# A change to a kernel

A Trainium2 kernel in raw Bass. Each change is traced through the code before it is run; then its result is given, and at the end why.

## The inputs

From the reference program:

~~~python
D_MODEL = 1024
BATCH = 1
SEQ = 512
DEPTH = 2
HEAD_DIM = 64
N_HEADS_DIL = 6
N_HEADS_DSA = 4
N_HEADS_MLA = 6
MIX_WIDTH = (N_HEADS_DIL + N_HEADS_DSA + N_HEADS_MLA) * HEAD_DIM
DILATIONS = ((128, 1), (512, 4), (2048, 16))
IDX_HEADS = 8
IDX_DIM = 64
DSA_TOPK = 256
Q_BLOCK = 128
MLA_Q_RANK = 256
MLA_KV_RANK = 128
MLA_NOPE = 64
MLA_ROPE = 32
MLA_V = 64
ROPE_THETA = 10000.0
N_BUCKETS = 32
MAX_DISTANCE = 2048
N_BIAS_HEADS = N_HEADS_DIL + N_HEADS_DSA
N_EXPERTS = 64
TOP_K = 8
EXPERT_FF = 256
SHARED_FF = 256
ROUTED_SCALE = 2.5
MOE_BLOCK = 128
DN_ALPHA = (2 * DEPTH) ** 0.25
DN_BETA = (8 * DEPTH) ** -0.25
LN_EPS = 1e-5
RMS_EPS = 1e-6
IN_SIZES = (
    N_HEADS_DIL * HEAD_DIM, N_HEADS_DIL * HEAD_DIM, N_HEADS_DIL * HEAD_DIM,
    N_HEADS_DSA * HEAD_DIM, N_HEADS_DSA * HEAD_DIM, N_HEADS_DSA * HEAD_DIM,
    IDX_HEADS * IDX_DIM, IDX_DIM, IDX_HEADS,
    MLA_Q_RANK, MLA_KV_RANK, MLA_ROPE,
)
VALUE_SEGMENTS = (2, 5)
IN_WIDTH = sum(IN_SIZES)
~~~

The reference program's inputs, by name, type and shape:

~~~text
x: float32 [1, 512, 1024]
positions: int32 [1, 512]
w_in: float32 [2, 1024, 2920]
mla_q_norm: float32 [2, 256]
mla_w_uq: float32 [2, 256, 576]
mla_kv_norm: float32 [2, 128]
mla_w_ukv: float32 [2, 128, 768]
w_out: float32 [2, 1024, 1024]
ln1_g: float32 [2, 1024]
ln1_b: float32 [2, 1024]
router_w: float32 [2, 1024, 64]
router_bias: float32 [2, 64]
exp_w1: float32 [2, 64, 1024, 256]
exp_w3: float32 [2, 64, 1024, 256]
exp_w2: float32 [2, 64, 256, 1024]
sh_w1: float32 [2, 1024, 256]
sh_w3: float32 [2, 1024, 256]
sh_w2: float32 [2, 256, 1024]
ln2_g: float32 [2, 1024]
ln2_b: float32 [2, 1024]
rel_bias: float32 [32, 10]
~~~

## The kernel

This version passes the check below. Parts that the changes do not touch are left out, as marked.

~~~python
import math
from contextlib import ExitStack
import numpy as np
import concourse.bass as bass
import concourse.mybir as mybir
from concourse.alu_op_type import AluOpType as ALU
F32 = mybir.dt.float32
I32 = mybir.dt.int32
F32R = mybir.dt.float32r
BF16 = mybir.dt.bfloat16
ACT = mybir.ActivationFunctionType
AX = mybir.AxisListType
P = 128
D, SEQ, DEPTH = 1024, 512, 2
NT = SEQ // P
KD = D // P
HD = 64
H_DIL, H_DSA, H_MLA = 6, 4, 6
DILATIONS = ((128, 1), (512, 4), (2048, 16))
H_IDX = 8
TOPK_KEYS = min(256, SEQ // 4)
RQ, RKV, NOPE, ROPE = 256, 128, 64, 32
MQ = NOPE + ROPE
# ... lines 24 to 28 left out
SCALE = HD ** -0.5
MLA_SCALE = MQ ** -0.5
NEG = -1e30
TAKEN = -3e38
CAP = 100
MAX_PASSES = -(-SEQ // CAP)
NOT_ROUTED = 4096.0
ABSENT = 8192.0
PLACES = SEQ * TOPK
# ... lines 38 to 47 left out
CHUNKS = ((C_IW, REST_WIDTH // 2), (C_IW + REST_WIDTH // 2, REST_WIDTH // 2), (C_IK, HD), (C_IQ, 256), (C_IQ + 256, 256),
# ... lines 49 to 55 left out
SPAN = P + SEQ - 1
# ... lines 57 to 61 left out
def _constants():
    k = np.arange(SPAN + 1)
    dist = SEQ - 1 - k
# ... lines 65 to 68 left out
    addend = np.concatenate([np.repeat(logcount[None], H_DIL, 0),
                             np.repeat(np.where(causal, 0.0, NEG)[None], H_DSA, 0)])
# ... lines 71 to 78 left out
    mask = np.where(p[:, None] + (SEQ - P) - np.arange(SEQ)[None] >= 0, 0.0, NEG)
# ... lines 80 to 91 left out
    at = -(-nc.sbuf_base // 32) * 32
# ... lines 93 to 100 left out
def _setup(nc, d, sb):
    with ExitStack() as ctx:
        S = _named(ctx, nc, "consts_in x_in table_in positions_in bias_psum bias_row bias_row_out flip0_in flip1_in flip2_in flip3_in flip4_in mask_in bias_turned bias_out bias_stored "
                            "angle quarter sines numbers tokens")
# ... lines 105 to 114 left out
        bias = ctx.enter_context(nc.sbuf_tensor("bias_set", [P, 10, SEQ], F32))
        flipped = ctx.enter_context(nc.sbuf_tensor("flipped", [P, 10, SEQ], F32))
        ps = ctx.enter_context(nc.psum_tensor("ps_bias", [P, 2, 512], F32))
# ... lines 118 to 120 left out
        with nc.Block() as block:
            @block.sync
            def _(sp):
# ... lines 124 to 134 left out
                for i in range(5):
                    sp.dma_start(flipped[:, 2 * i:2 * i + 2, :],
                                 bass.AP(d["bias_rows"].tensor, 2 * i * (SPAN + 1), [[1, P], [SPAN + 1, 2], [1, SEQ]])
# ... lines 138 to 156 left out
                    if h >= 4:
                        pe.wait_ge(S["bias_out"], h - 3)
                    pe.matmul(ps_f[h % 4][:], once[:, 0:P], flipped[:, h, :], start=True, stop=True
                              ).then_inc(S["bias_turned"], 1)
            @block.vector
            def _(dve):
                dve.wait_ge(S["table_in"], 48)
                for c in range(2):
                    dve.wait_ge(S["bias_psum"], c + 1)
                    dve.scalar_tensor_tensor(out=brow[:, c * half:(c + 1) * half], in0=ps[0:10, c, 0:half],
                                             scalar=1.0 / SCALE, in1=addend[:, c * half:(c + 1) * half],
                                             op0=ALU.mult, op1=ALU.add).then_inc(S["bias_row"], 1)
                dve.wait_ge(S["consts_in"], 32)
                dve.tensor_copy(sb["number"][:], once[:, P:P + CAP]).then_inc(S["numbers"], 1)
                dve.tensor_copy(sb["ones"][:], once[:, P + CAP:]).then_inc(S["numbers"], 1)
                dve.wait_ge(S["positions_in"], 32)
                parts = sb["parts"]
                token = sb["row"][:, TOKEN_AT:TOKEN_AT + NT].unsqueeze(2).to_broadcast([P, NT, NE])
                dve.tensor_copy(parts[:, :, :, IDX], token).then_inc(S["tokens"], 1)
                dve.memset(parts[:, :, :, PART - 1], 0.0).then_inc(S["tokens"], 1)
                dve.wait_ge(S["tokens"], 1)
                dve.tensor_tensor(parts[:, :, :, IDX_LOW], token, parts[:, :, :, IDX], ALU.subtract).then_inc(S["tokens"], 1)
                dve.tensor_copy(pos_f[:], pos_i[:]).then_inc(S["angle"], 1)
                dve.wait_ge(S["angle"], 1)
                for t in range(NT):
                    dve.tensor_scalar(ang[:, t, 1, :], sb["row"][:, 0:ROPE // 2], pos_f[:, t:t + 1], None,
                                      ALU.mult).then_inc(S["angle"], 1)
                sines = ang[:, :, 1, :]
                steps = 1 + NT
                def done(i):
                    nonlocal steps
                    i.then_inc(S["angle"], 1)
                    steps += 1
                    dve.wait_ge(S["angle"], steps)
                dve.wait_ge(S["angle"], steps)
                done(dve.tensor_scalar(turns[:], sines, 1.0 / (2 * math.pi), None, ALU.mult))
                done(dve.tensor_copy(turns_i[:], turns[:]))
                done(dve.tensor_copy(turns[:], turns_i[:]))
                c1 = 6.28125
                c2 = float(np.float32(round((2 * math.pi - c1) * 2 ** 21) / 2 ** 21))
                c3 = 2 * math.pi - c1 - c2
                for part in (c1, c2, c3):
                    done(dve.scalar_tensor_tensor(out=sines, in0=turns[:], scalar=-part, in1=sines,
                                                  op0=ALU.mult, op1=ALU.add))
                done(dve.tensor_scalar(ang[:, :, 0, :], sines, math.pi / 2, None, ALU.add))
                done(dve.tensor_scalar(turns[:], ang[:, :, 0, :], math.pi, -2 * math.pi, ALU.is_gt, ALU.mult))
                done(dve.tensor_tensor(ang[:, :, 0, :], ang[:, :, 0, :], turns[:], ALU.add))
                lim = 3.1415925
                dve.tensor_scalar(ang[:], ang[:], lim, -lim, ALU.min, ALU.max).then_inc(S["quarter"], 1)
            @block.scalar
            def _(act):
                act.wait_ge(S["quarter"], 1)
                act.activation(sb["rope"][:], ang[:], ACT.Sin).then_inc(S["sines"], 1)
                for h in range(10):
                    act.wait_ge(S["bias_turned"], h + 1)
                    act.copy(bias[:, h, :], ps_f[h % 4][:]).then_inc(S["bias_out"], 1)
        _restart(nc, S)
def _units():
    u = [("xT", k) for k in range(KD)]
    u += [("rest", 0, t) for t in range(NT)] + [("rest", 1, t) for t in range(NT)]
    u += [("ik",)] + [("iq", m) for m in range(4)]
    u += [("cqT", j) for j in range(2)] + [("ckvT",)]
    u += [("idx", i, g) for i in (3, 2, 1) for g in range(H_IDX)]
    u += [("mq", t, c) for t in range(NT) for c in range(2)]
    u += [("dqk", m) for m in range(6)]
    u += [("kn", h) for h in range(H_MLA)] + [("mv", t) for t in range(NT)]
    u += [("qT", h) for h in range(H_MLA)] + [("krT",)]
    u += [("dv", c, t) for c in range(2) for t in range(NT)]
    u += [("sqk", m) for m in range(4)] + [("sv", t) for t in range(NT)]
    return u
BANKS1 = 8
LOWER_AT = {(3, 8): 7, (2, 0): 8, (2, 10): 9, (1, 6): 10}
def _projections(nc, d, sb, l):
    units = _units()
    place = {x: i for i, x in enumerate(units)}
    chunk_of = {"rest": lambda x: x[1], "ik": lambda x: IK_CHUNK, "iq": lambda x: 3 + x[1] // 2,
                "dqk": lambda x: 5 + x[1] // 2, "dv": lambda x: 8 + x[1], "sqk": lambda x: 10 + x[1] // 2,
                "sv": lambda x: 12}
    last_use = {chunk_of[x[0]](x): u for u, x in enumerate(units) if x[0] in chunk_of}
    split_after = {last_use[c - 2]: c for c in range(2, len(CHUNKS))}
# ... lines 237 to 243 stand in the diff
        xT_hi = ctx.enter_context(nc.sbuf_tensor("xT_hi", [P, KD, SEQ], F32R))
        xT_lo = ctx.enter_context(nc.sbuf_tensor("xT_lo", [P, KD, SEQ], F32R))
        w_uq = ctx.enter_context(nc.sbuf_tensor("w_uq", [P, 2, H_MLA * MQ], F32))
        w_ukv = ctx.enter_context(nc.sbuf_tensor("w_ukv", [P, H_MLA, 2, HD], F32))
        g_q = ctx.enter_context(nc.sbuf_tensor("g_q", [P, 2], F32))
        g_kv = ctx.enter_context(nc.sbuf_tensor("g_kv", [P, 1], F32))
        ikT = ctx.enter_context(nc.sbuf_tensor("ikT", [P, SEQ], F32))
        rest = ctx.enter_context(nc.sbuf_tensor("rest", [P, NT, IN_WIDTH - REST0], F32))
        cqT = ctx.enter_context(nc.sbuf_tensor("cqT", [P, 2, SEQ], F32))
        ckvT = ctx.enter_context(nc.sbuf_tensor("ckvT", [P, SEQ], F32))
        q_tm = ctx.enter_context(nc.sbuf_tensor("q_tm", [P, NT, H_MLA, MQ], F32))
        iqT = q_tm[:].rearrange("p t h c -> p (t h c)")[:, 0:4 * SEQ].rearrange("p (m s) -> p m s", m=4)
        rot = ctx.enter_context(nc.sbuf_tensor("rot", [P, 2, NT, H_MLA, ROPE // 2], F32))
        kr = ctx.enter_context(nc.sbuf_tensor("kr", [P, NT, MQ], F32))
        rel = ctx.enter_context(nc.sbuf_tensor("rel", [P, 2, SEQ], F32))
        score = ctx.enter_context(nc.sbuf_tensor("score", [P, PEN_COLUMNS], F32))
        top8 = ctx.enter_context(nc.sbuf_tensor("top8", [P, 8], F32))
        ms = ctx.enter_context(nc.sbuf_tensor("ms", [P, 2, NT], F32))
        ps = [ctx.enter_context(nc.psum_tensor(f"pp{i}", [P, 512], F32)) for i in range(BANKS1)]
        x_sb = sb["x"]
        junk = score
        ident = sb["square"][:, 0:P]
        iw = lambda i, g: rest[:, i, g:g + 1]
        cq = rest[:, :, C_CQ - REST0:C_CKV - REST0]
        ckv = rest[:, :, C_CKV - REST0:C_KR - REST0]
        kraw = rest[:, :, C_KR - REST0:IN_WIDTH - REST0]
        cos, sin = sb["rope"][:, :, 0, :], sb["rope"][:, :, 1, :]
        with nc.Block() as block:
            @block.sync
            def _(sp):
                w = d["w_in"][bass.ds(l, 1)].rearrange("o (p k) c -> p (o k) c", k=KD)
                def chunk(c):
                    if c:
                        sp.wait_ge(S["w_lo"], c)
                    c0, n = CHUNKS[c]
                    sp.dma_start(wbuf[:, :, 0:n], w[:, :, c0:c0 + n]).then_inc(S["w_in"], 16)
                chunk(0)
                sp.dma_start(g_q[:], d["mla_q_norm"][bass.ds(l, 1)].rearrange("o (j p) -> p (o j)", p=P), allow_slow_non_contiguous=True).then_inc(S["small_in"], 16)
                sp.dma_start(g_kv[:], d["mla_kv_norm"][bass.ds(l, 1)].rearrange("o (j p) -> p (o j)", p=P), allow_slow_non_contiguous=True).then_inc(S["small_in"], 16)
                sp.dma_start(w_uq[:], d["mla_w_uq"][bass.ds(l, 1)].rearrange("o (j p) c -> p (o j) c", p=P)).then_inc(S["small_in"], 16)
                sp.dma_start(w_ukv[:].rearrange("p h a c -> p (h a c)"),
                             d["mla_w_ukv"][bass.ds(l, 1)].rearrange("o p c -> p (o c)")).then_inc(S["small_in"], 16)
                for c in range(1, len(CHUNKS)):
                    chunk(c)
            @block.tensor
            def _(pe):
                waited = set()
                for u, x in enumerate(units):
                    kind = x[0]
                    out = ps[u % BANKS1]
                    if u >= BANKS1:
                        pe.wait_ge(S["unit_out"], u - BANKS1 + 1)
                    if kind in chunk_of and chunk_of[kind](x) not in waited:
                        c = chunk_of[kind](x)
                        waited.add(c)
                        pe.wait_ge(S["w_lo"], c + 1)
                        wc_hi, wc_lo = w_hi[:, c % 2], w_lo[:, c % 2]
                    if x == ("rest", 0, 0):
                        pe.wait_ge(S["unit_out"], KD)
                        pe.wait_ge(S["xT_lo"], KD)
                    if kind == "xT":
                        for t in range(NT):
                            mm = pe.transpose(out[:, t * P:(t + 1) * P], x_sb[:, t, x[1]::KD], ident)
                    elif kind in ("rest", "dv", "sv"):
                        t = x[-1]
                        n = CHUNKS[c][1]
                        rows = slice(t * P, (t + 1) * P)
                        for k in range(KD):
                            pe.matmul(out[:, 0:n], xT_hi[:, k, rows], wc_hi[:, k, 0:n], start=(k == 0), stop=False)
                            pe.matmul(out[:, 0:n], xT_hi[:, k, rows], wc_lo[:, k, 0:n], start=False, stop=False)
                            mm = pe.matmul(out[:, 0:n], xT_lo[:, k, rows], wc_hi[:, k, 0:n],
                                           start=False, stop=(k == KD - 1))
                    elif kind in ("ik", "iq", "dqk", "sqk"):
                        m = x[1] % 2 if kind != "ik" else 0
                        cols = slice(m * P, (m + 1) * P)
                        for k in range(KD):
                            pe.matmul(out[:, :], wc_hi[:, k, cols], xT_hi[:, k, :], start=(k == 0), stop=False)
                            pe.matmul(out[:, :], wc_hi[:, k, cols], xT_lo[:, k, :], start=False, stop=False)
                            mm = pe.matmul(out[:, :], wc_lo[:, k, cols], xT_hi[:, k, :],
                                           start=False, stop=(k == KD - 1))
                    elif kind in ("cqT", "ckvT"):
                        if x == ("cqT", 0):
                            pe.wait_ge(S["latent_ready"], 2 * NT)
                        for t in range(NT):
                            src = cq[:, t, x[1] * P:(x[1] + 1) * P] if kind == "cqT" else ckv[:, t, :]
                            mm = pe.transpose(out[:, t * P:(t + 1) * P], src, ident)
                    elif kind == "idx":
# ... lines 331 to 333 left out
                        a = HD * (g % 2)
                        mm = pe.matmul(out[:, 0:P * (i + 1)], iqT[a:a + HD, g // 2, i * P:(i + 1) * P],
                                       ikT[a:a + HD, 0:P * (i + 1)], start=True, stop=True)
                    elif kind == "mq":
# ... lines 338 to 341 left out
                        n = H_MLA * MQ // 2
# ... lines 343 to 345 left out
                    elif kind == "kn":
                        mm = pe.matmul(out[0:HD, :], w_ukv[:, x[1], 0, :], ckvT[:, :], start=True, stop=True)
                    elif kind == "mv":
                        mm = pe.matmul(out[:, 0:H_MLA * HD].rearrange("p (h c) -> p h c", c=HD),
                                       ckvT[:, x[1] * P:(x[1] + 1) * P], w_ukv[:, :, 1, :],
                                       start=True, stop=True)
                    elif kind == "qT":
                        if x[1] == 0:
                            pe.wait_ge(S["q_roped"], 2)
                        for t in range(NT):
                            mm = pe.transpose(out[0:MQ, t * P:(t + 1) * P], q_tm[:, t, x[1], :], ident)
                    elif kind == "krT":
                        pe.wait_ge(S["k_roped"], 2)
                        pe.wait_ge(S["kr_zero"], 1)
                        for t in range(NT):
                            mm = pe.transpose(out[0:MQ, t * P:(t + 1) * P], kr[:, t, :], ident)
# ... lines 362 to 369 left out
            def _(act):
# ... lines 371 to 376 left out
                for u, x in enumerate(units):
                    kind = x[0]
                    src = ps[u % BANKS1]
                    act.wait_ge(S["unit_made"], u + 1)
                    if kind == "xT":
                        o = act.copy(xT_hi[:, x[1], :], src[:, :])
                    elif kind == "rest":
                        c0, n = CHUNKS[x[1]]
                        o = act.copy(rest[:, x[2], c0 - REST0:c0 - REST0 + n], src[:, 0:n])
                    elif kind == "ik":
                        o = act.copy(ikT[:, :], src[:, :])
                    elif kind == "iq":
                        o = act.copy(iqT[:, x[1], :], src[:, :])
                    elif kind == "cqT":
                        if x[1] == 0:
                            act.wait_ge(S["small_in"], 64)
                        o = act.activation(cqT[:, x[1], :], src[:, :], ACT.Copy, scale=g_q[:, x[1]:x[1] + 1])
                    elif kind == "ckvT":
                        o = act.activation(ckvT[:, :], src[:, :], ACT.Copy, scale=g_kv[:, 0:1])
                    elif kind == "idx":
# ... lines 397 to 400 left out
                        o = act.activation(rel[:, n % 2, 0:w], src[:, 0:w], ACT.Relu)
                    elif kind == "mq":
                        hh = H_MLA // 2
                        o = act.copy(q_tm[:, x[1], x[2] * hh:(x[2] + 1) * hh, :].rearrange("p h c -> p (h c)"),
                                     src[:, 0:hh * MQ])
                    elif kind == "kn":
                        o = act.copy(sb["mkT"][0:HD, x[1], :], src[0:HD, :])
                    elif kind == "mv":
                        o = act.copy(sb["mv"][:, x[1], :], src[:, 0:H_MLA * HD])
                    elif kind == "qT":
                        o = act.copy(sb["mqT"][0:MQ, x[1], :], src[0:MQ, :])
                    elif kind == "krT":
                        o = act.copy(sb["mkT"][HD:MQ, :, :],
                                     src[HD:MQ, :].unsqueeze(1).to_broadcast([ROPE, H_MLA, SEQ]))
                    elif kind == "dqk":
                        o = act.copy(sb["dqkT"][:, x[1], :], src[:, :])
                    elif kind == "dv":
                        o = act.copy(sb["dv"][:, x[2], x[1] * 192:x[1] * 192 + 192], src[:, 0:192])
                    elif kind == "sqk":
                        o = act.copy(sb["sqkT"][:, x[1], :], src[:, :])
                    elif kind == "sv":
                        o = act.copy(sb["sv"][:, x[1], :], src[:, 0:256])
# ... lines 423 to 427 left out
                    if x == ("rest", 1, NT - 1):
                        act.wait_ge(S["unit_out"], u + 1)
                        for t in range(NT):
                            if t:
                                act.wait_ge(S["squares"], 2 * t)
                            act.activation(junk[:, 0:RQ], cq[:, t, :], ACT.Square,
                                           accum_out=ms[:, 0, t:t + 1]).then_inc(S["squares"], 1)
                            act.wait_ge(S["squares"], 2 * t + 1)
                            act.activation(junk[:, 0:RKV], ckv[:, t, :], ACT.Square,
                                           accum_out=ms[:, 1, t:t + 1]).then_inc(S["squares"], 1)
                        act.wait_ge(S["mean_squares"], 2)
                        act.activation(ms[:], ms[:], ACT.Sqrt).then_inc(S["root"], 1)
            @block.vector
            def _(dve):
                steps = 0
                def step(i):
                    nonlocal steps
                    i.then_inc(S["dve_step"], 1)
                    steps += 1
                    dve.wait_ge(S["dve_step"], steps)
                def lower(c):
                    dve.wait_ge(S["w_hi"], c + 1)
                    raw, hi, lo = halves(c)
                    dve.tensor_tensor(lo, raw, hi.bitcast(F32), ALU.subtract).then_inc(S["w_lo"], 1)
                dve.memset(kr[:, :, 0:HD], 0.0).then_inc(S["kr_zero"], 1)
                for k in range(KD):
                    dve.wait_ge(S["unit_out"], k + 1)
                    dve.tensor_tensor(xT_lo[:, k, :], ps[k][:], xT_hi[:, k, :].bitcast(F32), ALU.subtract
                                      ).then_inc(S["xT_lo"], 1)
                for c in range(4):
                    lower(c)
                dve.wait_ge(S["squares"], 2 * NT)
                for j, n in enumerate((RQ, RKV)):
                    dve.tensor_scalar(ms[:, j, :], ms[:, j, :], 1.0 / n, RMS_EPS, ALU.mult, ALU.add
                                      ).then_inc(S["mean_squares"], 1)
                dve.wait_ge(S["root"], 1)
                step(dve.reciprocal(ms[:], ms[:]))
                for t in range(NT):
                    dve.tensor_scalar(cq[:, t, :], cq[:, t, :], ms[:, 0, t:t + 1], None, ALU.mult
                                      ).then_inc(S["latent_ready"], 1)
                    dve.tensor_scalar(ckv[:, t, :], ckv[:, t, :], ms[:, 1, t:t + 1], None, ALU.mult
                                      ).then_inc(S["latent_ready"], 1)
                for c in range(4, 7):
                    lower(c)
                n = 0
                for i in (3, 2, 1):
                    w = P * (i + 1)
                    sc = score[:, PEN_AT[i]:PEN_AT[i] + w]
                    for g in range(H_IDX):
                        dve.wait_ge(S["unit_out"], place[("idx", i, g)] + 1)
                        if g == 0:
                            o = dve.tensor_scalar(sc, rel[:, n % 2, 0:w], iw(i, g), None, ALU.mult)
                        else:
                            dve.wait_ge(S["rel_used"], n)
                            o = dve.scalar_tensor_tensor(out=sc, in0=rel[:, n % 2, 0:w], scalar=iw(i, g),
                                                         in1=sc, op0=ALU.mult, op1=ALU.add)
                        o.then_inc(S["rel_used"], 1)
                        n += 1
                    dve.wait_ge(S["rel_used"], n)
                    diag = score[:, PEN_AT[i] + w - P:PEN_AT[i] + w]
                    step(dve.tensor_tensor(diag, diag, sb["mask"][:, SEQ - P:SEQ], ALU.add))
                for i in (3, 2, 1):
                    w = P * (i + 1)
                    sc = score[:, PEN_AT[i]:PEN_AT[i] + w]
                    for q in range(TOPK_KEYS // 8):
                        if (i, q) in LOWER_AT:
                            lower(LOWER_AT[i, q])
                        step(dve.max(top8[:], sc))
                        step(dve.match_replace(sc, top8[:], sc, TAKEN))
                    dve.tensor_scalar(sb["pen"][:, PEN_AT[i]:PEN_AT[i] + w], sc, TAKEN / 2, NEG, ALU.is_gt, ALU.mult)
                for c in range(11, len(CHUNKS)):
                    lower(c)
            @block.gpsimd
            def _(pool):
                steps = 0
                def step(i):
                    nonlocal steps
                    i.then_inc(S["pool_step"], 1)
                    steps += 1
                    pool.wait_ge(S["pool_step"], steps)
                half = ROPE // 2
                def rope(lo, hi, out_lo, out_hi, c, s, r, done):
                    step(pool.tensor_tensor(r[0], lo, s, ALU.mult))
                    step(pool.tensor_tensor(r[1], hi, s, ALU.mult))
                    step(pool.tensor_tensor(out_lo, lo, c, ALU.mult))
# ... lines 513 to 518 stand in the diff
                pool.wait_ge(S["unit_out"], place[("mq", NT - 1, 1)] + 1)
                bc = lambda a: a.unsqueeze(2).to_broadcast([P, NT, H_MLA, half])
                lo, hi = q_tm[:, :, :, NOPE:NOPE + half], q_tm[:, :, :, NOPE + half:MQ]
                pool.wait_ge(S["k_roped"], 2)
                rope(lo, hi, lo, hi, bc(cos), bc(sin), [rot[:, j] for j in range(2)], S["q_roped"])
        _restart(nc, S)
def _attention(nc, d, sb, l):
    heads = ([("mla", h) for h in range(H_MLA)] + [("dil", h) for h in range(H_DIL)]
             + [("dsa", h) for h in range(H_DSA)])
    column = {"dil": 0, "dsa": H_DIL, "mla": H_DIL + H_DSA}
# ... lines 529 to 537 stand in the diff
        probsT = ctx.enter_context(nc.sbuf_tensor("probsT", [P, NTB, SEQ], F32))
        negmax = ctx.enter_context(nc.sbuf_tensor("negmax", [P, NU], F32))
        total = ctx.enter_context(nc.sbuf_tensor("total", [P, NU], F32))
        recip = ctx.enter_context(nc.sbuf_tensor("recip", [P, NU], F32))
        dsa_bias = ctx.enter_context(nc.sbuf_tensor("dsa_bias", [P, H_DSA, PEN_COLUMNS], F32))
# ... lines 543 to 566 stand in the diff
            w = P * (i + 1)
            if kind == "mla":
                return sb["mask"][:, SEQ - w:SEQ]
            if kind == "dil" or i == 0:
                return bias[:, h + (H_DIL if kind == "dsa" else 0), SEQ - w:SEQ]
            return dsa_bias[:, h, at[i]:at[i] + w]
        with nc.Block() as block:
            @block.sync
            def _(sp):
                sp.dma_start(bias[:], d["bias_tiles"]).then_inc(S["bias_in"], 16)
                sp.dma_start(sb["w_out"][:], d["w_out"][bass.ds(l, 1)].rearrange("o (p k) c -> p (o k) c", k=KD)
                             ).then_inc(S["w_out_in"], 16)
                sp.wait_ge(S["w_out_in"], 16)
            @block.tensor
            def _(pe):
                def scores(u):
                    kind, h, i = units[u]
# ... lines 584 to 589 stand in the diff
                    kind, h, i = units[u]
                    pe.wait_ge(S["probs_out"], u + 1)
                    for j in range(i + 1):
                        mm = pe.transpose(ps_t[u % NTB][:, j * P:(j + 1) * P], probs[:, u % NP, j * P:(j + 1) * P], ident)
                    mm.then_inc(S["turned"], 1)
                def values(u):
                    kind, h, i = units[u]
                    pe.wait_ge(S["probsT_out"], u + 1)
                    n = u // NT
                    if i == 0 and n >= 2:
                        pe.wait_ge(S["head_out"], n - 1)
                    for j in range(i + 1):
                        mm = pe.matmul(ps_o[n % 2][:, i, 0:HD], probsT[:, u % NTB, j * P:(j + 1) * P],
                                       v_of(kind, h, j), start=(j == 0), stop=(j == i))
                    mm.then_inc(S["heads_made"], 1)
                scores(0)
                scores(1)
                for u in range(NU):
                    if u + 2 < NU:
                        scores(u + 2)
                    turn(u)
                    if u >= 1:
                        values(u - 1)
                values(NU - 1)
            @block.vector
            def _(dve):
                def head_out(n):
                    kind, h = heads[n]
                    dve.wait_ge(S["probs_out"], NT * (n + 1))
                    dve.reciprocal(recip[:, NT * n:NT * n + NT], total[:, NT * n:NT * n + NT]).then_inc(S["recips"], 1)
                    dve.wait_ge(S["recips"], n + 1)
                    dve.wait_ge(S["heads_made"], NT * (n + 1))
                    c = (column[kind] + h) * HD
                    dve.tensor_tensor(o_sb[:, :, c:c + HD], ps_o[n % 2][:, :, 0:HD],
                                      recip[:, NT * n:NT * n + NT].unsqueeze(2).to_broadcast([P, NT, HD]),
                                      ALU.mult).then_inc(S["head_out"], 1)
                for u, (kind, h, i) in enumerate(units):
                    w = P * (i + 1)
                    dve.wait_ge(S["scores_made"], u + 1)
                    if u >= NS:
                        dve.wait_ge(S["probs_out"], u - NS + 1)
                    if kind == "dil" and h == 0 and i == 0:
                        dve.wait_ge(S["bias_in"], 16)
                    if kind == "dsa" and i:
                        dve.wait_ge(S["pen_added"], 3 * h + i)
                    dve.tensor_tensor_reduce(neg[:, u % NS, 0:w], ps_s[u % NS][:, 0:w], bias_of(kind, h, i),
                                             -(MLA_SCALE if kind == "mla" else SCALE), 3e38, ALU.add, ALU.min,
                                             negmax[:, u:u + 1]).then_inc(S["logits_out"], 1)
                    if i == 2 and u > NT:
                        head_out(u // NT - 1)
                head_out(len(heads) - 1)
            @block.scalar
            def _(act):
                def probs_t(u):
                    w = P * (units[u][2] + 1)
                    act.wait_ge(S["turned"], u + 1)
                    if u >= NTB:
                        act.wait_ge(S["heads_made"], u - NTB + 1)
                    act.copy(probsT[:, u % NTB, 0:w], ps_t[u % NTB][:, 0:w]).then_inc(S["probsT_out"], 1)
                for u, (kind, h, i) in enumerate(units):
                    w = P * (i + 1)
                    act.wait_ge(S["logits_out"], u + 1)
                    if u >= NP:
                        act.wait_ge(S["turned"], u - NP + 1)
                    act.activation(probs[:, u % NP, 0:w], neg[:, u % NS, 0:w], ACT.Exp, bias=negmax[:, u:u + 1],
                                   scale=-1.0, accum_out=total[:, u:u + 1]).then_inc(S["probs_out"], 1)
                    if u >= 1:
                        probs_t(u - 1)
# ... lines 658 to 669 stand in the diff
    act.wait_ge(S["mean"], t + 1)
    act.activation(junk[:], r, ACT.Square, bias=st[:, 1, t:t + 1], accum_out=st[:, 2, t:t + 1]).then_inc(S["variance"], 1)
def _norm_deviation(act, S, st, t):
    act.wait_ge(S["variance_eps"], t + 1)
    act.activation(st[:, 3, t:t + 1], st[:, 3, t:t + 1], ACT.Sqrt).then_inc(S["deviation"], 1)
def _norm_mean(dve, S, st, t):
    dve.wait_ge(S["row_sum"], t + 1)
    dve.tensor_scalar(st[:, 1, t:t + 1], st[:, 0, t:t + 1], -1.0 / D, None, ALU.mult).then_inc(S["mean"], 1)
def _norm_centre(dve, S, r, st, gain, out, t):
    dve.wait_ge(S["mean"], t + 1)
    dve.scalar_tensor_tensor(out=out, in0=r, scalar=st[:, 1, t:t + 1], in1=gain[:], op0=ALU.add, op1=ALU.mult
                             ).then_inc(S["centred"], 1)
def _norm_variance(dve, S, st, t):
    dve.wait_ge(S["variance"], t + 1)
    dve.tensor_scalar(st[:, 3, t:t + 1], st[:, 2, t:t + 1], 1.0 / D, LN_EPS, ALU.mult, ALU.add).then_inc(S["variance_eps"], 1)
def _norm_scale(dve, S, st, shift, out, t, done):
    dve.wait_ge(S["deviation"], t + 1)
    dve.reciprocal(st[:, 4, t:t + 1], st[:, 3, t:t + 1]).then_inc(S["inverse"], 1)
    dve.wait_ge(S["inverse"], t + 1)
    dve.wait_ge(S["centred"], t + 1)
    dve.scalar_tensor_tensor(out=out, in0=out, scalar=st[:, 4, t:t + 1], in1=shift[:], op0=ALU.mult, op1=ALU.add
                             ).then_inc(done, 1)
def _mix_and_route(nc, d, sb, l):
    with ExitStack() as ctx:
        S = _named(ctx, nc, NORM_SEMS + " norm_in small_in shared_in oT_made oT_out mixed mix_read x1_ready x1_out x1T_made x1T_out "
                            "logits_made exps up_made silu_out gated down_made acc_ready rows_cleared "
                            "ahead_in mask_ready pos_made pos_read route_step tables")
        T = lambda name, shape, dt=F32: ctx.enter_context(nc.sbuf_tensor(name, shape, dt))
        oT = T("oT", [P, 2, KD, P])
        r = T("r", [P, 2, D])
        junk = T("junk3", [P, D], BF16)
        st = T("st3", [P, 5, NT])
        gain, shift = T("gain1", [P, D]), T("shift1", [P, D])
        x1T = T("x1T", [P, KD, SEQ])
        rw = T("rw", [P, KD, NE])
        rb = T("rb", [P, NE])
        w13 = T("sh_w13", [P, 2, KD, SFF])
        w2 = T("sh_w2_sb", [P, 2, D])
        act_out = T("sh_silu", [P, 2, SEQ])
        e, s, sel, mask = (T(n, [P, NT, NE]) for n in ("e", "s", "sel", "picked"))
        left, gate, place = sel, e, sel
        top8 = T("top8r", [P, NT, 8])
        gsum = T("gsum", [P, 2, NT])
        cnt = T("cnt", [P, MAX_PASSES])
        ps = lambda name, shape: ctx.enter_context(nc.psum_tensor(name, shape, F32))
        ps_a, ps_mix, ps_x = ps("ps_a", [P, KD, P]), ps("ps_mix", [P, D]), ps("ps_x", [P, KD, P])
        ps_r, ps_c = ps("ps_r", [P, 2, NT, NE]), ps("ps_c", [P, 512])
        flat_a, flat_x = (q[:].rearrange("p k c -> p (k c)") for q in (ps_a, ps_x))
        early = SEQ - P
        square = sb["square"]
        ident, earlier, ones = square[:, 0:P], square[:, P:2 * P], square[:, 2 * P:3 * P]
        x_sb, o_sb = sb["x"], sb["o"]
        up_bank = [flat_a[:, 0:512], flat_a[:, 512:1024], ps_mix[:, 0:512], ps_mix[:, 512:1024]]
        dn_bank = [flat_x, flat_a]
        with nc.Block() as block:
            @block.sync
            def _(sp):
                row = lambda name, n: d[name][bass.ds(l, 1)].to_broadcast([P, n])
                sp.dma_start(gain[:], row("ln1_g", D)).then_inc(S["norm_in"], 16)
                sp.dma_start(shift[:], row("ln1_b", D)).then_inc(S["norm_in"], 16)
                sp.dma_start(rb[:], row("router_bias", NE)).then_inc(S["small_in"], 16)
                sp.dma_start(rw[:], d["router_w"][bass.ds(l, 1)].rearrange("o (p k) e -> p (o k) e", k=KD)).then_inc(S["small_in"], 16)
                for j, name in enumerate(("sh_w1", "sh_w3")):
                    sp.dma_start(w13[:, j], d[name][bass.ds(l, 1)].rearrange("o (p k) f -> p (o k) f", k=KD)).then_inc(S["shared_in"], 16)
                sp.dma_start(w2[:], d["sh_w2"][bass.ds(l, 1)].rearrange("o (m p) c -> p (o m) c", p=P)).then_inc(S["shared_in"], 16)
                _load_ahead(sp, d, sb, l, S["ahead_in"])
                for t in range(NT):
                    sp.wait_ge(S["x1_ready"], t + 1)
                    sp.dma_start(d["x1_rows"][t * P:(t + 1) * P, :], x_sb[:, t, :]).then_inc(S["x1_out"], 16)
                sp.wait_ge(S["x1_out"], 64)
                sp.wait_ge(S["ahead_in"], AHEAD)
            @block.gpsimd
            def _(pool):
                pool.memset(sb["rows"][:], 0.0).then_inc(S["rows_cleared"], 1)
                pool.wait_ge(S["rows_cleared"], 1)
            @block.tensor
            def _(pe):
                def turn_o(t):
                    if t:
                        pe.wait_ge(S["oT_out"], t)
# ... lines 750 to 801 left out
                for q in (0, 2, 1, 3):
                    shared_up(q, early, SEQ).then_inc(S["up_made"], 1)
# ... lines 804 to 915 left out
LAP = 8
# ... lines 917 to 950 left out
def _experts(nc, d, sb, l):
    with ExitStack() as ctx:
        S = _named(ctx, nc, "up0_in up1_in up2_in up3_in dn0_in dn1_in dn2_in dn3_in hot_ready picked_made index_ready "
                            "rows0_in rows1_in rows2_in rows3_in rows_turned rows_hi_a rows_hi_b rows_lo up_hi_a up_lo_a up_hi_b up_lo_b dn_hi dn_lo "
                            "half_made up_made silu_out hidden_ready hidden_turned "
                            "hidden_hi hidden_lo down_made y_made y0_out y1_out y2_out y3_out shifted dma_turns ahead_in")
        T = lambda name, shape, dt=F32: ctx.enter_context(nc.sbuf_tensor(name, shape, dt))
# ... lines 958 to 966 left out
        index = T("index", [P, LAP, 2], I32)
# ... lines 968 to 973 left out
        ps = lambda name, shape: ctx.enter_context(nc.psum_tensor(name, shape, F32))
# ... lines 975 to 982 left out
        with nc.Block() as block:
# ... lines 984 to 1005 left out
            def _(pool):
                def gather(x):
# ... lines 1008 to 1011 left out
                    pool.indirect_dma_start(rows[0:CAP, x.slot, :], None, d["x1_rows"],
                                            bass.IndirectOffsetOnAxis(ap=index[0:CAP, x.step, 0:1], axis=0),
                                            bounds_check=SEQ - 1, oob_is_err=False).then_inc(S[f"rows{x.slot}_in"], 16)
                def put(x):
                    pool.wait_ge(S["y_made"], x.n + 1)
                    pool.sem_inc(S["dma_turns"], 1)
                    pool.indirect_dma_start(d["y_rows"], bass.IndirectOffsetOnAxis(ap=index[0:CAP, x.step, 1:2], axis=0),
# ... lines 1019 to 1033 left out
            def _(pe):
# ... lines 1035 to 1076 left out
                def down(x):
# ... lines 1078 to 1082 left out
                    for c in range(2):
                        for j in range(2):
                            y_out, cols = ps_y[0:CAP, c * 512:(c + 1) * 512], slice(c * 512, (c + 1) * 512)
                            hi, lo = hiddenT_hi[:, b, j, :], hiddenT_lo[:, b, j, :]
                            w_hi, w_lo = w2_hi[:, b, j, cols], w2_lo[x.slot][:, j, cols]
# ... lines 1088 to 1109 left out
            def _(dve):
# ... lines 1111 to 1117 left out
                def indices(x):
# ... lines 1119 to 1122 left out
                    with nc.allow_low_precision(reason="sums of two whole numbers below 2**14"):
                        dve.tensor_reduce(index[0:CAP, x.step, :], ps_p[0:CAP, 0:GATES].rearrange("p (v q) -> p v q", q=2),
# ... lines 1125 to 1240 left out
def _second_norm(nc, d, sb, l):
    with ExitStack() as ctx:
        S = _named(ctx, nc, NORM_SEMS + " gain2_in shift2_in y0_in y1_in y2_in y3_in half_summed summed x_ready")
# ... lines 1244 to 1251 left out
        ps = [ctx.enter_context(nc.psum_tensor(f"ps_sum{i}", [P, D], F32)) for i in range(2)]
        ident = sb["square"][:, 0:P]
        x = sb["x"]
        with nc.Block() as block:
# ... lines 1256 to 1266 left out
            def _(pe):
                for t in range(NT):
# ... lines 1269 to 1271 left out
                    for c in range(2):
                        cols = slice(c * 512, (c + 1) * 512)
                        pe.matmul(ps[t % 2][:, cols], ident, x[:, t, cols], start=True, stop=False)
                        for s in range(HALF):
                            mm = pe.matmul(ps[t % 2][:, cols], ident, got[:, t % 2, s, cols], start=False, stop=(s == HALF - 1))
# ... lines 1277 to 1306 left out
def trunk(nc, d, out):
    with ExitStack() as ctx:
        T = lambda name, shape, dt=F32: ctx.enter_context(nc.sbuf_tensor(name, shape, dt))
        d["x1_rows"] = nc.dram_tensor("x1_rows", [SEQ, D], F32).ap()
        d["y_rows"] = nc.dram_tensor("y_rows", [PLACES, D], F32).ap()
        d["bias_rows"] = nc.dram_tensor("bias_rows", [10, SPAN + 1], F32).ap()
        d["bias_tiles"] = nc.dram_tensor("bias_tiles", [P, 10, SEQ], F32).ap()
        sb = {"x": T("x_sb", [P, NT, D]),
              "mask": T("mask", [P, SEQ]), "square": T("square", [P, 3 * P]),
# ... lines 1316 to 1319 left out
        with nc.Fori(0, DEPTH) as l:
            with ExitStack() as routed:
                with ExitStack() as late:
                    right = lambda stack, name, shape, dt=F32: stack.enter_context(nc.sbuf_tensor(name, shape, dt, side="right"))
                    with ExitStack() as mixer:
                        M = lambda name, shape: mixer.enter_context(nc.sbuf_tensor(name, shape, F32))
                        sb |= {"dqkT": M("dqkT", [P, 6, SEQ]), "sqkT": M("sqkT", [P, 4, SEQ]),
                               "dv": M("dv", [P, NT, H_DIL * HD]), "sv": M("sv", [P, NT, H_DSA * HD]),
                               "mqT": M("mqT", [P, H_MLA, SEQ]), "mkT": M("mkT", [P, H_MLA, SEQ]),
                               "mv": M("mv", [P, NT, H_MLA * HD]), "pen": M("pen", [P, PEN_COLUMNS])}
# ... lines 1330 to 1348 left out
def kernel(**inputs):
# ... lines 1350 to 1355 left out
    out = nc.dram_tensor("out", [1, SEQ, D], F32, kind="ExternalOutput").ap()
# ... lines 1357 to 1359 left out
~~~

## The check

Each version is built for the chip and then run in the instruction-level simulator with its race detector on. The run must end, and the outputs must be finite and agree with the reference within bounds. A version can fail by a data race, a semaphore race, a deadlock, NaN or inf, wrong values, a read of memory that it has not written, or a refusal by the build. The simulator fills memory that was never written with NaN and refuses most reads of bytes that still belong to an earlier tile.

## Change 1, to the kernel above

~~~diff
--- before.py
+++ after.py
@@ -237,7 +237,7 @@
     split_after[place[("rest", 0, 1)]] = 1
     with ExitStack() as ctx:
         S = _named(ctx, nc, "w_in w_hi w_lo xT_lo small_in unit_made unit_out rel_used "
-                            "squares mean_squares root latent_ready dve_step q_roped k_roped pool_step kr_zero")
+                            "squares mean_squares root latent_ready dve_step q_roped k_roped pool_step kr_zero rest_zero")
         wbuf = ctx.enter_context(nc.sbuf_tensor("wbuf", [P, KD, CHUNK_MAX], F32))
         w_hi = ctx.enter_context(nc.sbuf_tensor("w_hi", [P, 2, KD, CHUNK_MAX], F32R))
         w_lo = ctx.enter_context(nc.sbuf_tensor("w_lo", [P, 2, KD, CHUNK_MAX], F32R))
@@ -513,6 +513,9 @@
                     step(pool.tensor_tensor(out_hi, hi, c, ALU.mult))
                     pool.tensor_tensor(out_lo, out_lo, r[1], ALU.subtract).then_inc(done, 1)
                     pool.tensor_tensor(out_hi, out_hi, r[0], ALU.add).then_inc(done, 1)
+                for name in ("mqT", "mkT"):
+                    pool.memset(sb[name][MQ:P, :, :], 0.0).then_inc(S["rest_zero"], 1)
+                pool.wait_ge(S["rest_zero"], 2)
                 pool.wait_ge(S["unit_out"], place[("rest", 1, NT - 1)] + 1)
                 rope(kraw[:, :, 0:half], kraw[:, :, half:ROPE], kr[:, :, HD:HD + half], kr[:, :, HD + half:MQ],
                      cos, sin, [rot[:, j, :, 0, :] for j in range(2)], S["k_roped"])
@@ -529,9 +532,10 @@
     units = [(kind, h, i) for kind, h in heads for i in range(NT)]
     NU = len(units)
     NS, NP, NTB = 3, 3, 2
+    PADS = 4
     with ExitStack() as ctx:
         S = _named(ctx, nc, "scores_made logits_out probs_out turned probsT_out heads_made head_out "
-                            "pen_added recips w_out_in bias_in")
+                            "pen_added recips w_out_in bias_in pad_zero q_padded")
         bias = ctx.enter_context(nc.sbuf_tensor("bias", [P, 10, SEQ], F32))
         neg = ctx.enter_context(nc.sbuf_tensor("neg_logits", [P, NS, SEQ], F32))
         probs = ctx.enter_context(nc.sbuf_tensor("probs", [P, NP, SEQ], F32))
@@ -543,24 +547,22 @@
         ps_s = [ctx.enter_context(nc.psum_tensor(f"ps_s{i}", [P, 512], F32)) for i in range(NS)]
         ps_t = [ctx.enter_context(nc.psum_tensor(f"ps_t{i}", [P, 512], F32)) for i in range(NTB)]
         ps_o = [ctx.enter_context(nc.psum_tensor(f"ps_o{i}", [P, NT, P], F32)) for i in range(2)]
+        q_pad = ctx.enter_context(nc.sbuf_tensor("q_pad", [P, PADS, SEQ], F32))
+        padded = [x for x in heads if x[0] != "mla"]
         ident = sb["square"][:, 0:P]
         o_sb = sb["o"]
         at = PEN_AT
         def q_of(kind, h, i):
             cols = slice(i * P, (i + 1) * P)
-            a = HD * (h % 2)
+            if kind == "mla":
+                return sb["mqT"][:, h, cols]
+            return q_pad[:, padded.index((kind, h)) % PADS, cols]
+        def k_of(kind, h, w):
             if kind == "dil":
-                return sb["dqkT"][a:a + HD, h // 2, cols]
+                return sb["dqkT"][:, H_DIL // 2 + h // 2, 0:w]
             if kind == "dsa":
-                return sb["sqkT"][a:a + HD, h // 2, cols]
-            return sb["mqT"][0:MQ, h, cols]
-        def k_of(kind, h, w):
-            a = HD * (h % 2)
-            if kind == "dil":
-                return sb["dqkT"][a:a + HD, H_DIL // 2 + h // 2, 0:w]
-            if kind == "dsa":
-                return sb["sqkT"][a:a + HD, H_DSA // 2 + h // 2, 0:w]
-            return sb["mkT"][0:MQ, h, 0:w]
+                return sb["sqkT"][:, H_DSA // 2 + h // 2, 0:w]
+            return sb["mkT"][:, h, 0:w]
         def v_of(kind, h, j):
             return sb[{"dil": "dv", "dsa": "sv", "mla": "mv"}[kind]][:, j, h * HD:(h + 1) * HD]
         def bias_of(kind, h, i):
@@ -584,6 +586,8 @@
                     w = P * (i + 1)
                     if u >= NS:
                         pe.wait_ge(S["logits_out"], u - NS + 1)
+                    if kind != "mla" and i == 0:
+                        pe.wait_ge(S["q_padded"], padded.index((kind, h)) + 1)
                     pe.matmul(ps_s[u % NS][:, 0:w], q_of(kind, h, i), k_of(kind, h, w),
                               start=True, stop=True).then_inc(S["scores_made"], 1)
                 def turn(u):
@@ -658,12 +662,30 @@
                 probs_t(NU - 1)
             @block.gpsimd
             def _(pool):
+                def pad(n):
+                    kind, h = padded[n]
+                    if n >= PADS:
+                        pe_done = NT * (heads.index(padded[n - PADS]) + 1)
+                        pool.wait_ge(S["scores_made"], pe_done)
+                    if n:
+                        pool.wait_ge(S["q_padded"], n)
+                    a = HD * (h % 2)
+                    src = sb["dqkT" if kind == "dil" else "sqkT"]
+                    pool.tensor_copy(q_pad[a:a + HD, n % PADS, :], src[a:a + HD, h // 2, :]).then_inc(S["q_padded"], 1)
+                pool.memset(q_pad[:], 0.0).then_inc(S["pad_zero"], 1)
+                pool.wait_ge(S["pad_zero"], 1)
+                for n in range(PADS):
+                    pad(n)
+                pool.wait_ge(S["q_padded"], PADS)
                 pool.wait_ge(S["bias_in"], 16)
                 for h in range(H_DSA):
                     for i in range(1, NT):
                         w = P * (i + 1)
                         pool.tensor_tensor(dsa_bias[:, h, at[i]:at[i] + w], bias[:, H_DIL + h, SEQ - w:SEQ],
                                            sb["pen"][:, PEN_AT[i]:PEN_AT[i] + w], ALU.add).then_inc(S["pen_added"], 1)
+                pool.wait_ge(S["pen_added"], 3 * H_DSA)
+                for n in range(PADS, len(padded)):
+                    pad(n)
         _restart(nc, S)
 NORM_SEMS = "row_sum mean variance variance_eps deviation inverse centred"
 def _norm_squares(act, S, r, st, junk, t):
~~~

### Trace

1. The hunks in order.
- Hunk 1: `_projections` gains the semaphore `rest_zero`.
- Hunk 2: GpSimd zeroes `sb["mqT"][96:128]` and `sb["mkT"][96:128]` (MQ = 64 + 32 = 96), all 6 heads, and waits for `rest_zero` to reach 2.
- Hunk 3: `PADS = 4`; semaphores `pad_zero`, `q_padded` in `_attention`.
- Hunk 4: new SBUF tensor `q_pad` [128, 4, 512] F32, list `padded`; `q_of` and `k_of` now return operands of 128 partitions.
- Hunk 5: `scores(u)` waits on `q_padded` at tile 0 of each non-MLA head.
- Hunk 6: GpSimd zeroes `q_pad`, runs `pad(0..3)`, then the `pen_added` additions, then `pad(4..9)`.

2. Semaphore names. Both phases end in `_restart(nc, S)`, which receives the whole `S`. The bodies of `_named` and `_restart` are left out. One name is added to the first phase and two to the second, against the 256 on the core, of which some are reserved.

3. Do the memsets of hunk 2 meet another access? ScalarE writes `sb["mqT"][0:MQ, x[1], :]`, `sb["mkT"][0:HD, x[1], :]` and `sb["mkT"][HD:MQ, :, :]`: partitions 0 to 95. The memsets write partitions 96 to 127, in SBUF, starting on a quadrant boundary, 32 partitions. The ranges are disjoint. `pool.wait_ge(S["rest_zero"], 2)` needs both increments, so the zeros have landed before the following `rope`, and so before the phase ends. The tensors are allocated inside `nc.Fori(0, DEPTH)`, and the memsets run again in layer 1.

4. MLA scores. `sb["mqT"][:, h, cols]` is [128, 128], `sb["mkT"][:, h, 0:w]` is [128, w]. Rows 0 to 95 hold what they held before; rows 96 to 127 contribute 0 × 0. Every partition has a writer under its own name, and the sum is unchanged.

5. Keys of the other heads. `k_of` now reads all 128 partitions of `dqkT[:, 3 + h // 2]` and `sqkT[:, 2 + h // 2]`. The writers are `act.copy(sb["dqkT"][:, x[1], :], src[:, :])` for m = 0..5 and `act.copy(sb["sqkT"][:, x[1], :], src[:, :])` for m = 0..3, whole tiles from matmuls with 128 weight columns. The other half holds the partner head's finite keys, so the result is right only if the query's other half is zero.

6. Is the other half of each slot always zero? `padded` is dil 0..5 (n = 0..5) and dsa 0..3 (n = 6..9). `pad(n)` writes partitions `a:a + HD` with `a = HD * (h % 2)` into slot `n % 4`.
- Slot 0: n = 0, 4, 8 are dil 0, dil 4, dsa 2; a = 0 each time.
- Slot 1: n = 1, 5, 9 are dil 1, dil 5, dsa 3; a = 64.
- Slot 2: n = 2, 6 are dil 2, dsa 0; a = 0.
- Slot 3: n = 3, 7 are dil 3, dsa 1; a = 64.
Each slot only ever receives one half; the other keeps the zeros of `pool.memset(q_pad[:], 0.0)`. The source `src[a:a + HD, h // 2, :]` is the old query operand, and `q_of` picks the same slot by `padded.index((kind, h)) % PADS`. Values agree with the old ones.

7. GpSimd ordering around `q_pad`. The Trainium skill, GPSIMD Engine Reference, states that consecutive Pool instructions are no barrier between cores, so explicit waits are needed. `pool.wait_ge(S["pad_zero"], 1)` stands between the memset and `pad(0)`. `pool.wait_ge(S["q_padded"], n)` stands before each later copy, so only one copy is in flight and value n + 1 means that copies 0..n are complete. The copies are SBUF to SBUF on equal partitions, starting at 0 or 64, which GpSimd may access.

8. Read after write. Head index of `padded[n]` is 6 + n, so its units are 24 + 4n to 27 + 4n. `scores(24)` waits for `q_padded` ≥ 1, `scores(40)` for ≥ 5, `scores(60)` for ≥ 10; ten pads give 10. Tiles i = 1..3 come later on the TensorE stream than that wait. The zero half is ordered through `pad_zero` and then `q_padded`. The read is covered on every trip.

9. Write after read. For n ≥ 4, `pe_done = NT * (heads.index(padded[n - PADS]) + 1)` = 4(n + 3). For n = 4 it is 28: units 0..27, the last reader of slot 0 being unit 27. For n = 6 it is 36, last reader 35. For n = 9 it is 48, and dil 5 occupies units 44..47. `scores_made` rises by one on each score matmul; the Trainium skill, TensorE: Matmul & The Clock Gate, states that matmuls start and end in program order, so a count of 28 means unit 27 has finished reading.

10. Is there a cycle? `pad(4)` needs `scores_made` ≥ 28 and is needed by `scores(40)`; `pad(9)` needs 48 and is needed by `scores(60)`. The gap is 12 units each time, and units below 40 need only pads 0..3, which wait on nothing from TensorE. The additions sit before `pad(4)` and wait on `bias_in` ≥ 16, a DMA issued first on the sync queue. Their first consumer is `dve.wait_ge(S["pen_added"], 3 * h + i)` at unit 49. `pool.wait_ge(S["pen_added"], 3 * H_DSA)` asks for 12, and 4 heads × 3 tiles give 12. Every wait can be met.

11. Neighbours of the additions. `pool.wait_ge(S["q_padded"], PADS)` precedes them and the `pen_added` wait follows; they touch `dsa_bias`, `bias` and `pen`, none of which the pads touch. The last pad is awaited by TensorE at unit 60, before the phase ends. The diff removes no wait; only the bodies of `q_of` and `k_of` go.

12. PSUM. Outputs stay `ps_s[u % NS][:, 0:w]` with `start=True, stop=True`, 128 partitions, w ≤ 512. No bank is added: 3 + 2 + 2 = 7. All score matmuls now use the full 128 rows, so the earlier mix of row tiles disappears.

13. SBUF space. `q_pad` takes 4 × 512 × 4 = 8192 bytes per partition. Printed tensors of this phase: mixer 12 + 8 + 6 + 4 + 12 + 12 + 6 = 60 KiB plus `pen`; `bias` 20, `neg` 6, `probs` 6, `probsT` 4 KiB, `dsa_bias`; `x` 16, `mask` 2, `square` 1.5 KiB. The allocations of `o`, `w_out` and `PEN_COLUMNS` are left out, so the total cannot be formed. Assuming `o` 16, `w_out` 32, `pen` 4.5 and `dsa_bias` 18 KiB from their uses, the sum is near 194 KiB, against about 208 usable by the Trainium skill, SBUF — State Buffer. Other persistent tensors are not printed, so this stays an open risk.

14. Weighing. No fault follows from the printed lines. The riskiest new access is the overwrite of a `q_pad` slot, closed by `pool.wait_ge(S["scores_made"], pe_done)` and by the parity in step 6. The remaining doubt is a refusal for space, which rests on unseen lines. The version is expected to pass.

Verdict before the run: it passes the check (chance of passing: 82 in 100).

### Result

The version passed the check. It also gave the right result on a Trainium2 chip.

## Why change 1 passed

A near version failed with a data race:

~~~text
RaceCondition: Serialization hazard (Pool instruction with Q7 core 0 reading SBUF partitions 64-79 then Pool instruction with Q7 core 4 reading SBUF partitions 64-79): the earlier instruction is Pool instruction #24 and engine Pool is only synchronized with Pool instructions through #20 when the current instruction issues; two Q7 cores both reading, or both writing, the same 16 SBUF partitions at the same time can corrupt data and hang the Pool engine (seen on trn2 hardware). Make the Pool engine wait for the earlier instruction's completion before it issues the current one.
Earlier instruction:
[cut]
~~~

From that version to this one:

~~~diff
--- before.py
+++ after.py
@@ -668,4 +668,6 @@
                         pe_done = NT * (heads.index(padded[n - PADS]) + 1)
                         pool.wait_ge(S["scores_made"], pe_done)
+                    if n:
+                        pool.wait_ge(S["q_padded"], n)
                     a = HD * (h % 2)
                     src = sb["dqkT" if kind == "dil" else "sqkT"]
@@ -675,4 +677,5 @@
                 for n in range(PADS):
                     pad(n)
+                pool.wait_ge(S["q_padded"], PADS)
                 pool.wait_ge(S["bias_in"], 16)
                 for h in range(H_DSA):
@@ -681,4 +684,5 @@
                         pool.tensor_tensor(dsa_bias[:, h, at[i]:at[i] + w], bias[:, H_DIL + h, SEQ - w:SEQ],
                                            sb["pen"][:, PEN_AT[i]:PEN_AT[i] + w], ALU.add).then_inc(S["pen_added"], 1)
+                pool.wait_ge(S["pen_added"], 3 * H_DSA)
                 for n in range(PADS, len(padded)):
                     pad(n)
~~~

The fragile place is the GpSimd stream of `_attention`, where operands starting at different partitions follow each other. The Q7 cores are counted from the operand's start partition. `pad(n)` with `a = 64` therefore reads partitions 64-79 with core 0, while the `dsa_bias` additions start at partition 0 and read 64-79 with core 4. The near version's message gives the rule: two cores both reading, or both writing, the same 16 partitions at once can corrupt data and hang Pool, whatever tensors they touch.

The message as printed gives the earlier instruction only by number: #24, four after #20, the last one Pool had waited for. In the near version that last wait is `pad_zero` on the memset, and four copies follow it. The pair is therefore `pad(3)` (dil 3, `a = 64`) followed by the first `pool.tensor_tensor(dsa_bias[...])`, with only the `bias_in` wait between them. The pads themselves cannot be the pair: `a = 0` covers 0-63, and `a = 64` always maps 64-79 to core 0. `pool.wait_ge(S["q_padded"], PADS)` closes it, because `q_padded` reaches 4 only when the fourth copy is complete. `pool.wait_ge(S["pen_added"], 3 * H_DSA)` closes the reverse boundary: all 12 additions finish before `pad(4)`, and so before `pad(5)` at `a = 64`. Removing that wait alone is not run.

The values hold because 4 and 6 are even, so each slot always receives the same half. Slot reuse is ordered by `pool.wait_ge(S["scores_made"], pe_done)`.

The trace in hindsight. Steps 6, 8 and 9 decided the values and slot reuse; their counts (28, 36, 48; units 24, 40, 60) recount correctly. The trace missed the hazard the near version showed: step 11 quoted both waits but closed on the additions touching tensors "none of which the pads touch", whereas the conflict is between cores on the same partitions, whatever the tensor. Step 2 rested on the left-out `_named` and `_restart`; step 13 on guessed sizes for `o`, `w_out`, `pen` and `dsa_bias`. The result settles both doubts: the build accepted the space and the semaphores.

To carry over. When a change puts GpSimd instructions with a start partition other than 0 next to ones that start at 0, count the cores from each operand's start and check for a completion wait at every such boundary, even where the tensors differ and both only read.
